# A change to a kernel

A Trainium2 kernel in raw Bass. Each change is traced through the code before it is run; then its result is given, and at the end why.

## The inputs

From the reference program:

~~~python
D_MODEL = 2048
BATCH = 1
SEQ = 512
DEPTH = 1
DEC_BATCH = 8
DEC_SEQ = 4
PAST_LEN = 4096
PAGE_SIZE = 128
HEAD_DIM = 128
N_META = 16
H_ATT = D_MODEL // 256
H_CONV = D_MODEL // 512
H_MLSTM = D_MODEL // 512
D_ATT = H_ATT * HEAD_DIM
D_CONV = H_CONV * HEAD_DIM
D_MLSTM = H_MLSTM * HEAD_DIM
D_MIX = D_ATT + D_CONV + D_MLSTM
CONV_WIDTH = 3
D_FF = 4 * D_MODEL
Q_BLOCK = 128
CHUNK = 128
D_IN = 3 * D_ATT + 3 * D_CONV + 4 * D_MLSTM + 2 * H_MLSTM
ALPHA = (2 * DEPTH) ** 0.25
BETA_INIT = (8 * DEPTH) ** -0.25
SB_SCALE = HEAD_DIM ** -0.5
SB_BIAS_INIT = -6.0
MLSTM_K_SCALE = HEAD_DIM ** -0.5
LN_EPS = 1e-5
RMS_EPS = 1e-6
kernel_name = 'hymba_sb_conv_mlstm_step'
_drawn_inputs = setup_inputs
def setup_inputs(seed: int = 0) -> dict:
    key = jax.random.key(seed)
    ks = jax.random.split(key, 23)
    f32 = jnp.float32
    n_pages = PAST_LEN // PAGE_SIZE
    n_phys = (DEC_BATCH * n_pages * 5) // 4
    def nrm(k, shape, scale=1.0):
        return jax.random.normal(k, shape, f32) * scale
    page_table = jax.random.permutation(ks[4], n_phys)[: DEC_BATCH * n_pages]
    page_table = page_table.reshape(DEC_BATCH, n_pages).astype(jnp.int32)
    return {
        'x_prompt': nrm(ks[0], (BATCH, SEQ, D_MODEL)),
        'x_sample': nrm(ks[1], (DEC_BATCH, DEC_SEQ, D_MODEL)),
        'cache_k': nrm(ks[2], (DEPTH, n_phys, PAGE_SIZE, H_ATT, HEAD_DIM)),
        'cache_v': nrm(ks[3], (DEPTH, n_phys, PAGE_SIZE, H_ATT, HEAD_DIM)),
        'page_table': page_table,
        'state_conv': nrm(ks[5], (DEPTH, DEC_BATCH, CONV_WIDTH - 1, D_CONV)),
        'state_C': nrm(ks[6], (DEPTH, DEC_BATCH, H_MLSTM, HEAD_DIM, HEAD_DIM), 0.1),
        'state_n': nrm(ks[7], (DEPTH, DEC_BATCH, H_MLSTM, HEAD_DIM), 0.1),
        'state_m': nrm(ks[8], (DEPTH, DEC_BATCH, H_MLSTM)),
        'meta_tokens': nrm(ks[9], (N_META, D_MODEL)),
        'w_in': nrm(ks[10], (DEPTH, D_MODEL, D_IN), D_MODEL ** -0.5),
        'sb_bias': SB_BIAS_INIT + nrm(ks[22], (DEPTH, H_ATT), 0.1),
        'conv_w': nrm(ks[11], (DEPTH, CONV_WIDTH, D_CONV), CONV_WIDTH ** -0.5),
        'b_i': nrm(ks[12], (DEPTH, H_MLSTM), 0.1),
        'b_f': 3.0 + nrm(ks[13], (DEPTH, H_MLSTM), 0.5),
        'g_mix': 1.0 + nrm(ks[14], (DEPTH, D_MIX), 0.05),
        'w_out': nrm(ks[15], (DEPTH, D_MIX, D_MODEL), BETA_INIT * D_MIX ** -0.5),
        'ln1_g': 1.0 + nrm(ks[16], (DEPTH, D_MODEL), 0.05),
        'ln1_b': nrm(ks[17], (DEPTH, D_MODEL), 0.02),
        'w_up': nrm(ks[18], (DEPTH, D_MODEL, D_FF), D_MODEL ** -0.5),
        'w_down': nrm(ks[19], (DEPTH, D_FF, D_MODEL), BETA_INIT * D_FF ** -0.5),
        'ln2_g': 1.0 + nrm(ks[20], (DEPTH, D_MODEL), 0.05),
        'ln2_b': nrm(ks[21], (DEPTH, D_MODEL), 0.02),
    }
def setup_inputs(seed=0):
    import zlib
    import numpy as np
    out = dict(_drawn_inputs(seed))
    spreads = {}
    factors = {'ln1_b': 2.687, 'ln2_b': 2.772}
    for name, (base, spread) in spreads.items():
        noise = np.random.default_rng([zlib.crc32(name.encode()), seed]).standard_normal(out[name].shape)
        drawn = base * np.exp(spread * noise) if base else spread * noise
        out[name] = __import__('jax').numpy.asarray(drawn.astype(out[name].dtype))
    for name, factor in factors.items():
        out[name] = (out[name] * factor).astype(out[name].dtype)
    return out
~~~

## The kernel

This version passes the check below. Parts that the changes do not touch are left out, as marked.

~~~python
import math
from contextlib import ExitStack
import concourse.bass as bass
from concourse import mybir
F32 = mybir.dt.float32
F32R = mybir.dt.float32r
I32 = mybir.dt.int32
ALU = mybir.AluOpType
ACT = mybir.ActivationFunctionType
P = 128
D = 2048
KT = D // P
KH = KT // 2
NMETA, SEQ = 16, 512
TP = NMETA + SEQ
NB, NQ = 8, 4
NS = NB * NQ
T = TP + NS
HALF = T // 2
NTT = 5
TAIL = T - 4 * P
TM = T - NMETA
HALF_M = TM // 2
TT = [(t * P, P if t < 4 else TAIL) for t in range(NTT)]
TTM = [(t * P, P if t < 4 else NS) for t in range(NTT)]
HA, HC, HM = 8, 4, 4
HD = 128
NPAGE, PAGE = 32, 128
DFF = 4 * D
SCALE = HD ** -0.5
# ... lines 31 to 35 left out
U_MQ, U_MK, U_MV, U_MO = (3 * HA + 3 * HC + i * HM for i in range(4))
U_GATE = U_MO + HM
COL_GATE = U_GATE * HD
class Chain:
    def __init__(self, eng, sem, base=0):
        self.eng, self.sem, self.base, self.n = eng, sem, base, 0
    def __call__(self, ins):
        self.n += 1
        ins.then_inc(self.sem, 1)
# ... lines 45 to 59 left out
NSTEP = 8
NR = PAGE // 32
NJ = HA // 2
ROW = HA * HD
# ... lines 64 to 103 left out
def phase_project(nc, dram, keep):
# ... lines 105 to 109 left out
    with ExitStack() as ctx:
        def sb(name, shape, dt=F32):
            return ctx.enter_context(nc.sbuf_tensor("prj_" + name, shape, dt))
# ... lines 113 to 115 left out
        def ps(name, shape):
            return ctx.enter_context(nc.psum_tensor("prj_" + name, shape, F32))
# ... lines 118 to 122 left out
        k_nat = [base[:, i * NR * ROW:(i + 1) * NR * ROW].rearrange("p (r n) -> p r n", r=NR) for i in range(2)]
# ... lines 124 to 144 left out
        x_nat = [k_nat[t // 2][:, 2 * (t % 2):2 * (t % 2) + 2, :] for t in range(4)] + [v_nat[:, 0:2, :]]
        x_nat = [x.rearrange("p a n -> p (a n)") for x in x_nat]
        G = ps("G", [P, 4, 512])
        S = ps("S", [P, 2, 512])
        O, X = ps("O", [P, 512]), ps("X", [P, 512])
        BANKS = [G[:, i, :] for i in range(4)] + [S[:, 0, :], S[:, 1, :], O[:, :], X[:, :]]
# ... lines 151 to 185 left out
        def _(sp):
# ... lines 187 to 189 left out
            for t, (t0, r) in enumerate(TT):
# ... lines 191 to 193 left out
                elif t < 4:
                    sp.dma_start(x_nat[t], xp[t0 - NMETA:t0 - NMETA + P, :]).then_inc(x_in[t], 16)
                else:
                    sp.dma_start(x_nat[4][0:NMETA, :], xp[SEQ - NMETA:SEQ, :]).then_inc(x_in[4], 16)
                    sp.dma_start(x_nat[4][NMETA:TAIL, :], xs).then_inc(x_in[4], 16)
            def load_v(m):
                if value_before(m) is not None:
                    sp.wait_ge(av_done, value_before(m) + 1)
                elif m >= LAST:
# ... lines 203 to 262 left out
        def _(po):
            G_ = nc.gpsimd
# ... lines 265 to 274 left out
            for quarter in range(4):
                ins = G_.iota(lane[32 * quarter:32 * (quarter + 1), :], pattern=[[0, NB * NSTEP]], base=0, channel_multiplier=1)
            ins.then_inc(consts, 1)
# ... lines 278 to 281 left out
            G_.tensor_tensor(key_rows[:, :], page_of_row[:, :], lane[:, :], ALU.add).then_inc(consts, 1)
# ... lines 283 to 292 left out
            for n in range(NB * NSTEP):
# ... lines 294 to 297 left out
                G_.indirect_dma_start(out=flat(k_nat[n % 2][:, :, :]), out_offset=None, in_=cache,
# ... lines 299 to 306 left out
            G_.affine_select(out=same, in_=same, compare_op=ALU.is_ge, fill=0.0, base=0, pattern=[[-NQ, TAIL // NQ], [0, NQ]],
                             channel_multiplier=1).then_inc(consts, 1)
            po.wait_ge(consts, 8)
            G_.affine_select(out=same, in_=same, compare_op=ALU.is_ge, fill=0.0, base=NQ - 1, pattern=[[NQ, TAIL // NQ], [0, NQ]],
# ... lines 311 to 314 left out
            G_.affine_select(out=mask_tail[:, 512:T], in_=mask_tail[:, 512:T], compare_op=ALU.is_gt, fill=0.0, base=0,
                             pattern=[[-1, TAIL]], channel_multiplier=1)
# ... lines 317 to 321 left out
        def _(pe):
# ... lines 323 to 337 left out
            def product_of(n, u, j, nk, width, k0, first, end):
# ... lines 339 to 341 left out
                for half in range(2):
                    cols = half_columns(u, half)
                    out = G[:, 2 * j + half, 0:cols.stop - cols.start]
# ... lines 345 to 434 left out
        def _(ac):
# ... lines 436 to 451 left out
            def evac(u):
# ... lines 453 to 457 left out
                banks = G[:, 2 * (u % 2):2 * (u % 2) + 2, 0:(T - at) // 2]
                if u < HA:
                    A(qs[:, u, :], G[:, 2 * (u % 2) + 1, HALF_M - NS:HALF_M], ACT.Copy)
# ... lines 461 to 464 left out
                if U_MO <= u < U_GATE:
                    ins = A(out, banks, ACT.Sigmoid)
                else:
                    ins = A(out, banks, ACT.Copy, scale=(SCALE if U_MK <= u < U_MV else 1.0))
                ins.then_inc(evac_done, 1)
# ... lines 470 to 473 left out
            def queries(b):
# ... lines 475 to 479 left out
                for quarter in range(4):
                    for db in range(4):
# ... lines 482 to 484 left out
                        ins = A(out, qs[32 * db:32 * (db + 1), :, NQ * b:NQ * (b + 1)].rearrange("p (j g) q -> p j g q", g=2), ACT.Copy)
                ins.then_inc(q_done, 1)
# ... lines 487 to 544 left out
        def _(dv):
# ... lines 546 to 563 left out
            def k_transpose(k):
# ... lines 565 to 567 left out
                V.transpose(flat(kT[:, :, :, :, :].rearrange("p r h b i -> p r (h b i)")), flat(k_nat[k % 2][:, :, :]))\
                    .then_inc(kt_done, 1)
            def kept(b, half):
                dv.wait_ge(p_done, 2 * b + half + 1)
                out = left[:, 1:513] if half else left[:, 513:1025]
                step(V.tensor_scalar(out, prob[:, 512 * half:512 * (half + 1)][:, ::-1], -1.0, 1.0, ALU.mult, ALU.add))
# ... lines 574 to 583 left out
            def take_output(b):
                dv.wait_ge(oT_ps, b + 1)
                for g in range(2):
                    src = X[:, g * HD:(g + 1) * HD].rearrange("p (j c) -> p j c", j=NJ)[:, :, NQ * g:NQ * (g + 1)]
                    ins = V.tensor_copy(o_dec[:, g:HA:2, NQ * b:NQ * (b + 1)], src)
                ins.then_inc(o_taken, 1)
# ... lines 590 to 592 left out
            def gates_before_log():
                dv.wait_ge(gate_in, 80)
                V.tensor_scalar(ig, ig, bi, None, ALU.add)
                step(V.tensor_scalar(f, f, bf, None, ALU.add))
# ... lines 597 to 599 left out
            def gates_scanned():
# ... lines 601 to 603 left out
                step(V.tensor_tensor_scan(cf, m_run, lf, 0.0, ALU.mult, ALU.add))
                V.tensor_copy(x1, ig)
                V.tensor_copy(f, lf)
                step(V.tensor_tensor(seg_tmp, seg(lf), m0, ALU.add))
                V.scalar_tensor_tensor(x1[:, 0:1], lf[:, 0:1], 0.0, ig[:, 0:1], ALU.add, ALU.max)
# ... lines 609 to 611 left out
                step(V.tensor_tensor_scan(m_run, f, x1, 0.0, ALU.add, ALU.max))
# ... lines 613 to 616 left out
                for q in range(NQ):
                    ins = V.tensor_tensor(f[:, q:NS:NQ], seg(fade, q), m0, ALU.add)
                ins.then_inc(gate_dve, 1)
            def gate_columns():
                dv.wait_ge(gate_ps, 1)
                for n, out in enumerate((b_col, e_col)):
                    V.tensor_copy(out[:, 0:4, :], S[:, 0, 64 * n:64 * n + 4 * HM].rearrange("p (t m) -> p t m", t=4))
                    V.tensor_copy(out[0:TAIL, 4, :], S[0:TAIL, 0, 64 * n + 4 * HM:64 * n + 5 * HM])
# ... lines 625 to 645 left out
def phase_mix(nc, dram, keep, rest):
# ... lines 647 to 649 left out
    with ExitStack() as ctx:
        def sb(name, shape, dt=F32):
            return ctx.enter_context(nc.sbuf_tensor("mix_" + name, shape, dt))
        def sem(name):
            return ctx.enter_context(nc.semaphore("mix_" + name))
        def ps(name, shape):
            return ctx.enter_context(nc.psum_tensor("mix_" + name, shape, F32))
# ... lines 657 to 666 left out
        attnT4 = sb("attnT4", [P, NTT, TAIL])
        own = sb("own", [P, NS])
        mask_tail, mask_lt = keep["mask_tail"], keep["mask_lt"]
        mask_le, mask_tail_le = sb("mask_le", [P, P]), sb("mask_tail_le", [TAIL, TAIL])
        tn = sb("tn", [TAIL, HA])
# ... lines 672 to 674 left out
        gap_col, bias_not = sb("gap_col", [TAIL, 1]), sb("bias_not", [P, HA])
        bias_tail, bias_tail_not = sb("bias_tail", [TAIL, HA]), sb("bias_tail_not", [TAIL, HA])
        convw = sb("convw", [P, HC, 3])
        cnew = sb("cnew", [P, HC, 2 + 2 * NB])
        cout = sb("cout", [2 + 2 * NB, HC * HD])
        n0nat = sb("n0nat", [NB, HM, HD])
        n0T = sb("n0T", [P, HM, NB])
        csT = sb("csT", [P, HC, 2 * NB])
        cstate = sb("cstate", [2 * NB, HC * HD])
        sext = sb("sext", [P, NB * (2 + NQ)])
        uext, y = sb("uext", [P, T]), sb("y", [P, T])
        qsc = sb("qsc", [P, NB, TAIL])
        c0 = [sb(f"c0{i}", [P, NB, HD]) for i in range(2)]
        c0T = sb("c0T", [P, NB, HD + 1])
        m_row, sbc = sb("m_row", [P, HM, T]), sb("sbc", [P, HM, NS])
        wide = [TP, TP - P, TP - 2 * P, TP - 3 * P, TAIL]
        first = [sum(wide[0:k]) for k in range(NTT)]
        w_all = [shared[:, i * sum(wide):(i + 1) * sum(wide)] for i in range(2)]
        ws_all = shared[:, 2 * sum(wide):3 * sum(wide)]
        w = [[x[:, first[k]:first[k] + wide[k]] for k in range(NTT)] for x in w_all]
        ws = [ws_all[:, first[k]:first[k] + wide[k]] for k in range(NTT)]
        vn = [sb(f"vn{i}", [P, NTT, HD + 1]) for i in range(2)]
        kn = [kvn[i][:, 1, :, :] for i in range(2)]
        hn, vwp = kvn[0][:, 0, :, :], kvn[1][:, 0, :, :]
        vws = sb("vws", [TAIL, NB, HD])
        dens, inv = sb("dens", [P, NTT]), sb("inv", [P, NTT])
        cpr, npr, nsm = sb("cpr", [P, HD]), sb("npr", [1, HD]), sb("nsm", [NB, HD])
        sq = [x[:, 0:TM] for x in att[0] + att[1]] + [m_row[:, i, 0:TM] for i in range(HM)] + [x[:, 0:TM] for x in mls[0][2:4]]
        sd, rs = [mls[0][0][:, 0:HALF_M], keep["sd_late"]], mls[0][1][:, 0:HALF_M]
        pick = sb("pick", [P, 63])
        ident_r = sb("ident_r", [P, P], F32R)
        rs_hi, rs_lo = sb("rs_hi", [P, HALF_M], F32R), sb("rs_lo", [P, HALF_M], F32R)
        eps = sb("eps", [P, 1])
        G = [ps(f"G{i}", [P, 2, 512]) for i in range(2)]
        B4, B5, B6, B7 = (ps(f"B{i}", [P, 512]) for i in range(4, 8))
        S45 = [B4, B5]
        AT = [G[0][:, i, :] for i in range(2)]
# ... lines 712 to 717 stand in the diff
        c0_in = [sem(f"c0_in{i}") for i in range(2)]
        kv_out = [sem(f"kv_out{i}") for i in range(2)]
        mls_in = [sem(f"mls_in{i}") for i in range(2)]
        (small_in, state_in, consts, w_in, state_ps, state_taken, cols_taken, rows_in, kvT_done, kv_act, s_done, p_done, a_done,
         aT_ps, aT_done, o_ps, o_free, tail_done, dve, act, pool, cnew_ps, cout_done, conv_done,
         c0_ps, c0_copied, sml_ps, w_done, qsc_done, num_ps, den_done, hn_done, h_ps, h_done, vw_done,
         cp_ps, cs_ps, head_done, e_arg, e_done, m_out, sq_done, sq_ps, sd_done, rs_done, bc_ps,
         norm_done, w_hi0) = (sem(x) for x in (
             "small_in state_in consts w_in state_ps state_taken cols_taken rows_in kvT_done kv_act s_done p_done a_done "
             "aT_ps aT_done o_ps o_free tail_done dve act pool cnew_ps cout_done conv_done "
             "c0_ps c0_copied sml_ps w_done qsc_done num_ps den_done hn_done h_ps h_done vw_done "
             "cp_ps cs_ps head_done e_arg e_done m_out sq_done sq_ps sd_done rs_done bc_ps "
             "norm_done w_hi0").split())
        SPREAD = (G[1][:, 0, :], G[1][:, 1, :], B5, B6)
        SQ_ORDER = (*range(11), 12, 13, 14, 11, 15)
        GROUP_AT = [max(SQ_ORDER.index(h) for h in range(4 * i, 4 * i + 4)) + 1 for i in range(KT // 4)]
        nc.clear_and_free_semaphores(keep["prj_sems"])
        block = ctx.enter_context(nc.Block(no_gpsimd_drain=True))
        HALVES = [slice(0, HALF_M), slice(HALF_M, TM)]
        ORDER = (4, 3, 2, 1, 0)
        ML_ORDER = (0, 4, 1, 2, 3)
        ITEMS = NTT * HA
        @block.sync
        def _(sp):
            sp.dma_start(cstate[:, :], dram["state_conv"][0].rearrange("b j d -> (b j) d")).then_inc(state_in, 16)
            sp.dma_start(n0nat[:, :, :], dram["state_n"][0]).then_inc(state_in, 16)
            def load_att(h):
                if h >= 4:
                    sp.wait_ge(s_done, NTT * (h - 1))
                for j, u in enumerate((U_Q, U_K, U_V)):
                    sp.dma_start(att[h % 2][j][:, :], prj[u + h]).then_inc(att_in[h % 2], 16)
            def load_cnv(c):
                if c >= 2:
                    sp.wait_ge(conv_done, c - 1)
# ... lines 752 to 771 left out
            for m in range(HM):
                sp.dma_start(m_row[:, m, :], every_partition(rows[m, 0:T], T)).then_inc(rows_in, 16)
                sp.dma_start(sbc[:, m, :], every_partition(rows[m, T:T + NS], NS)).then_inc(rows_in, 16)
# ... lines 775 to 785 left out
        def _(pe):
# ... lines 787 to 794 left out
            def natural(v_T, k_T, v_bank, k_bank, tails):
                for t in range(4):
                    tr(v_bank[:, t * P:(t + 1) * P], v_T[:, t * P:(t + 1) * P], ident[:, :])
                for n, src in enumerate((v_T, k_T)):
                    tr(tails[0:TAIL, n * P:(n + 1) * P], src[:, 4 * P:T], ident[:, :])
# ... lines 800 to 802 left out
            def scores(i):
# ... lines 804 to 806 left out
                if n == 0:
# ... lines 808 to 811 left out
                    for bank, keys in ((S45[0], slice(0, 4 * P)), (S45[1], slice(4 * P, T))):
                        last = mm(bank[0:TAIL, 0:keys.stop - keys.start], q_T[:, 4 * P:T], k_T[:, keys], start=True, stop=True)
# ... lines 814 to 818 left out
            def turn(i):
# ... lines 820 to 825 left out
                if n == 0:
                    pe.wait_ge(kv_act, h + 1)
                    mm(B6[:, 320:320 + NS], along_row(tn[0:TAIL, h:h + 1], P), ident[0:TAIL, NMETA:TAIL], start=True, stop=True)
# ... lines 829 to 832 left out
            def weigh(i):
# ... lines 834 to 841 left out
                elif n == 1:
                    pe.wait_ge(state_taken, 1)
                out = B6[:, 256:256 + TAIL] if t == 4 else B7[:, t * P:(t + 1) * P]
# ... lines 845 to 849 left out
            for i in range(ITEMS + 3):
# ... lines 851 to 857 left out
                if i < ITEMS and n == 0:
# ... lines 859 to 861 left out
                    natural(v_T, k_T, KV[0], KV[1], B6)
# ... lines 863 to 866 left out
            def begin(m):
# ... lines 868 to 871 left out
                natural(v_T, k_T, KV[0], KV[1], B6)
            def similar(m, k):
                q_T, k_T, v_T, o_T = mls[m % 2]
                k0, kr = TT[k]
                if k == 0:
                    mm(SCORE[0], k_T[:, 0:P], q_T[:, 0:512], start=True, stop=True)
                    return mm(B5[:, 0:NMETA], k_T[:, 0:P], q_T[:, 512:TP], start=True, stop=True)
# ... lines 879 to 885 left out
            def gather(m):
                if m > 0:
                    pe.wait_ge(head_done, m)
                pe.wait_ge(w_done, NTT * (m + 1))
                v = vn[m % 2]
                for t, (t0, r) in enumerate(TT):
                    if t < 4:
                        for k in range(t + 1):
                            k0 = TT[k][0]
                            mm(N[t], ws[k][:, t0 - k0:t0 - k0 + P], v[:, k, :], start=(k == 0), stop=(k == t))
                    else:
                        mm(N[4][0:TAIL, :], ws[4][0:TAIL, :], v[0:TAIL, 4, :], start=True, stop=False)
                        for k in range(4):
                            k0 = TT[k][0]
                            mm(N[4][0:NMETA, :], ws[k][:, t0 - k0:t0 - k0 + NMETA], v[:, k, :], start=False, stop=False)
                pe.wait_ge(qsc_done, m + 1)
                pe.wait_ge(c0_copied, m + 1)
                for b in range(NB):
                    last = mm(N[4][0:TAIL, :], qsc[:, b, :], c0T[:, b, :], start=False, stop=(b == NB - 1))
                last.then_inc(num_ps, 1)
            def turn_head(m):
                pe.wait_ge(hn_done, m + 1)
                for t, (t0, r) in enumerate(TT):
                    last = tr(H4 if t == 4 else B7[:, t0:t0 + r], hn[0:r, t, :], ident[0:r, 0:r])
                last.then_inc(h_ps, 1)
            def update_prompt(m):
                k_nat, wm = kn[m % 2], w[m % 2]
                pe.wait_ge(vw_done, m + 1)
                pe.wait_ge(h_done, m + 1)
                for k in range(NTT):
                    kr = NMETA if k == 4 else P
                    mm(B7[:, 0:P], vwp[0:kr, k, :], k_nat[0:kr, k, :], start=(k == 0), stop=(k == 4))
                for k in range(NTT):
                    kr = NMETA if k == 4 else P
                    last_col = TP - 1 - TT[k][0]
# ... lines 921 to 932 stand in the diff
                    last = mm(G[1][32 * j:32 * (j + 1), c, 0:HALF_M], pick[:, 31 - i:63 - i],
                              sq[(4 * i + j) % len(sq)][:, c * HALF_M:(c + 1) * HALF_M], start=(i == 0), stop=(i == KT // 4 - 1))
                if c == 1:
                    last.then_inc(sq_ps, 1)
            for m in range(HM):
                begin(m)
                similar(m, 0)
                similar(m, 4).then_inc(sml_ps, 1)
                if m > 0:
                    turn_head(m - 1)
                pe.wait_ge(kv_act, HA + m + 1)
                similar(m, 1).then_inc(sml_ps, 1)
                if m > 0:
                    update_prompt(m - 1)
                pe.wait_ge(w_done, NTT * m + 1)
                similar(m, 2).then_inc(sml_ps, 1)
# ... lines 949 to 955 stand in the diff
                    pe.wait_ge(c0_copied, HM)
                    for c in range(2):
                        pick_heads(0, c)
                gather(m)
# ... lines 960 to 968 stand in the diff
            last.then_inc(cnew_ps, 1)
            pe.wait_ge(sd_done, 2)
            pe.wait_ge(rs_done, 2)
# ... lines 972 to 982 stand in the diff
            step = Chain(ac, act)
            def sigmoid(i):
                h, n = divmod(i, NTT)
                t = ORDER[n]
                r = TT[t][1]
                w = T if t == 4 else (t + 1) * P
                ac.wait_ge(s_done, i + 1)
                if i >= 2:
                    ac.wait_ge(a_done, i - 1)
                if i >= 3:
                    ac.wait_ge(aT_ps, i - 2)
                seen, kept = prob[i % 2][0:r, :], attn[i % 3][0:r, :]
                if t == 4:
                    bias, bias_off = bias_tail[:, h:h + 1], bias_tail_not[:, h:h + 1]
                    A(seen[:, 4 * P:T], S45[1][0:r, 0:TAIL], ACT.Sigmoid, bias=bias8[0:r, h:h + 1], scale=SCALE)
                    A(seen[:, 0:4 * P], S45[0][0:r, 0:4 * P], ACT.Sigmoid, bias=bias, scale=SCALE)
                    ins = A(kept[:, 0:4 * P], S45[0][0:r, 0:4 * P], ACT.Sigmoid, bias=bias_off, scale=-SCALE)
                else:
                    bank = S45[(t + 1) % 2]
                    ins = A(seen[:, 0:w], bank[0:r, 0:w], ACT.Sigmoid, bias=bias8[0:r, h:h + 1], scale=SCALE)
                    if w > P:
                        ins = A(kept[:, 0:w - P], bank[0:r, 0:w - P], ACT.Sigmoid, bias=bias_not[0:r, h:h + 1], scale=-SCALE)
                ins.then_inc(p_done, 1)
            def copy_aT(i):
                h, n = divmod(i, NTT)
                t = ORDER[n]
                r = TT[t][1]
                bank = AT[i % 2]
                ac.wait_ge(aT_ps, i + 1)
                if t == 4:
                    if h > 0:
                        ac.wait_ge(o_ps, NTT * (h - 1) + 1)
                    A(attnT4[:, 0:4, :], bank[:, 0:4 * r].rearrange("p (k r) -> p k r", k=4), ACT.Copy)
                    A(attnT4[0:r, 4, :], bank[0:r, 4 * r:5 * r], ACT.Copy).then_inc(aT_done, 1)
                else:
                    if i >= 3:
                        ac.wait_ge(o_ps, i - 1 if n >= 3 else i - 2)
                    A(attnT[n % 2][:, 0:t + 1, :], bank[:, 0:(t + 1) * P].rearrange("p (k r) -> p k r", k=t + 1),
# ... lines 1021 to 1023 left out
            for i in range(ITEMS + 3):
# ... lines 1025 to 1029 left out
                if i < ITEMS and n == 0:
# ... lines 1031 to 1037 left out
                    A(out[0:TAIL, :, 4, :], B6[0:TAIL, 0:2 * HD].rearrange("p (n d) -> p n d", n=2), ACT.Copy).then_inc(kv_act, 1)
# ... lines 1039 to 1053 left out
            for m in range(HM):
                v, k_nat, wm = vn[m % 2], kn[m % 2], w[m % 2]
                ac.wait_ge(kvT_done, HA + m + 1)
                if m >= 2:
                    ac.wait_ge(cs_ps, m - 1)
# ... lines 1059 to 1061 left out
                A(v[0:TAIL, 4, 0:HD], B6[0:TAIL, 0:HD], ACT.Copy)
                A(k_nat[:, 0:4, :], KV[1][:, :].rearrange("p (t d) -> p t d", t=4), ACT.Copy)
                A(k_nat[0:TAIL, 4, :], B6[0:TAIL, HD:2 * HD], ACT.Copy).then_inc(kv_act, 1)
# ... lines 1065 to 1082 left out
                for n in range(2):
                    ins = A(c0T[:, 4 * n:4 * n + 4, 0:HD], KV[n].rearrange("p (b v) -> p b v", b=4), ACT.Copy)
                ins.then_inc(c0_copied, 1)
                ac.wait_ge(e_done, NTT * (m + 1))
                ac.wait_ge(kv_act, HA + m + 1)
                ac.wait_ge(w_done, NTT * m + 2)
                if m > 0:
                    ac.wait_ge(cs_ps, m)
# ... lines 1091 to 1096 left out
                for b in range(NB):
                    col = NMETA + NQ * b + NQ - 1
                    ins = A(vws[:, b, :], v[0:TAIL, 4, 0:HD], ACT.Copy, scale=wm[4][0:TAIL, col:col + 1])
                ins.then_inc(vw_done, 1)
# ... lines 1101 to 1112 left out
                for t, (t0, r) in enumerate(TT):
                    ins = A(hn[0:r, t, :], N[t][0:r, 0:HD], ACT.Copy, scale=inv[0:r, t:t + 1])
                ins.then_inc(hn_done, 1)
# ... lines 1116 to 1118 left out
            for c in range(2):
                A(sd[c], G[1][:, c, 0:HALF_M], ACT.Sqrt, scale=1.0 / HD, bias=eps[:, 0:1]).then_inc(sd_done, 1)
# ... lines 1121 to 1125 left out
        def _(dv):
# ... lines 1127 to 1130 left out
            step(V.tensor_scalar(gap_col[:, :], mask_tail[:, 0:1], 1e30, -1e30, ALU.mult, ALU.add))
            step(V.tensor_scalar(bias_tail[:, :], bias8[0:TAIL, :], gap_col[:, :], None, ALU.add))
# ... lines 1133 to 1138 left out
            def stick(i):
# ... lines 1140 to 1147 left out
                step(V.tensor_scalar(a[:, own_keys], p[:, own_keys], -1.0, 1.0, ALU.mult, ALU.add))
# ... lines 1149 to 1153 left out
            for i in range(ITEMS + 4):
# ... lines 1155 to 1161 left out
                if n == 3 and h < HA:
                    dv.wait_ge(o_ps, NTT * h + 1)
                    step(V.tensor_tensor(own[:, :], o_dec[:, h, :], B6[:, 320:320 + NS], ALU.mult))
                    V.tensor_copy(hT[:, h, 512:TP], B6[:, 256:256 + NMETA])
                    V.tensor_tensor(hT[:, h, TP:T], own[:, :], B6[:, 256 + NMETA:256 + TAIL], ALU.add).then_inc(tail_done, 1)
            us = sext[:, :].rearrange("p (b j) -> p b j", b=NB)
            step(V.memset(uext[:, 0:2], 0.0))
            def convolve(c):
# ... lines 1170 to 1178 left out
                for j in range(3):
# ... lines 1180 to 1183 left out
                    else:
                        V.scalar_tensor_tensor(y[:, 0:TP], uext[:, j:j + TP], tap, y[:, 0:TP], ALU.mult, ALU.add)
                        step(V.scalar_tensor_tensor(ys, us[:, :, j:j + NQ], tap, ys, ALU.mult, ALU.add))
                V.tensor_tensor(hT[:, HA + c, :], bc[:, :], y[:, :], ALU.mult).then_inc(conv_done, 1)
            def arguments(m, places):
                for n in places:
# ... lines 1190 to 1192 left out
                    V.tensor_scalar(w[m % 2][k][0:kr, :], m_row[0:kr, m, k0:end], b_col[0:kr, k, m:m + 1], 0.0, ALU.add, ALU.min)\
                        .then_inc(e_arg, 1)
            def weights(m, n):
# ... lines 1196 to 1203 left out
                dv.wait_ge(sml_ps, 4 * m + max(n, 1))
                if k == 0:
                    V.tensor_tensor(out[:, 0:512], wk[:, 0:512], SCORE[0], ALU.mult)
                    ins = V.tensor_tensor(out[:, 512:TP], wk[:, 512:TP], B5[:, 0:NMETA], ALU.mult)
                else:
                    ins = V.tensor_tensor(out[0:kr, :], wk[0:kr, :], SCORE[k][0:kr, :], ALU.mult)
                ins.then_inc(w_done, 1)
            def old_state(m):
                q_T = mls[m % 2][0]
                dv.wait_ge(mls_in[m % 2], 64 * (m // 2 + 1))
                diag = qsc[:, 0, NMETA:NMETA + NQ]
                diag = bass.AP(diag.tensor, diag.offset, [diag.ap[0], [TAIL + NQ, NB], [1, NQ]])
                V.tensor_tensor(diag, q_T[:, TP:T].rearrange("p (b q) -> p b q", b=NB),
                                sbc[:, m, :].rearrange("p (b q) -> p b q", b=NB), ALU.mult)
                V.tensor_copy(c0T[:, :, HD], n0T[:, m, :]).then_inc(qsc_done, 1)
            def denominators(m):
                dv.wait_ge(num_ps, m + 1)
                V.tensor_copy(dens[:, 0:3], G[0][:, 0, HD:3 * (HD + 1):HD + 1])
                V.tensor_copy(dens[:, 3:4], N[3][:, HD:HD + 1])
                step(V.tensor_copy(dens[0:TAIL, 4:5], N[4][0:TAIL, HD:HD + 1]))
                step(V.tensor_scalar(inv[:, :], dens[:, :], -1.0, None, ALU.mult))
                step(V.tensor_tensor(dens[:, :], dens[:, :], inv[:, :], ALU.max))
                V.tensor_tensor(dens[:, 0:4], dens[:, 0:4], e_col[:, 0:4, m], ALU.max)
                step(V.tensor_tensor(dens[0:TAIL, 4:5], dens[0:TAIL, 4:5], e_col[0:TAIL, 4, m:m + 1], ALU.max))
                V.reciprocal(inv[:, :], dens[:, :]).then_inc(den_done, 1)
            def gate_head(m):
                o_T = mls[m % 2][3]
                dv.wait_ge(h_ps, m + 1)
                V.tensor_tensor(hT[:, HA + HC + m, 0:512], B7[:, :], o_T[:, 0:512], ALU.mult)
                V.tensor_tensor(hT[:, HA + HC + m, 512:T], H4, o_T[:, 512:T], ALU.mult).then_inc(h_done, 1)
            def update_prompt(m):
                dv.wait_ge(cp_ps, m + 1)
                if m > 0:
                    dv.wait_ge(m_out, 64 * m)
# ... lines 1238 to 1251 stand in the diff
            for m in range(HM):
                if m == 0:
                    dv.wait_ge(aT_ps, ITEMS - 1)
                arguments(m, range(NTT) if m == 0 else range(2, NTT))
                weights(m, 0)
                if m > 0:
                    gate_head(m - 1)
                weights(m, 1)
                weights(m, 2)
                if m > 0:
                    update_prompt(m - 1)
                weights(m, 3)
# ... lines 1264 to 1270 stand in the diff
                denominators(m)
# ... lines 1272 to 1290 stand in the diff
            step = Chain(po, pool)
            same = mask_tail_le[:, :].rearrange("p (g j) -> p g j", j=NQ)
            step(G_.memset(mask_tail_le[:, :], 1.0))
            step(G_.affine_select(out=same, in_=same, compare_op=ALU.is_ge, fill=0.0, base=0,
                                  pattern=[[-NQ, TAIL // NQ], [0, NQ]], channel_multiplier=1))
            step(G_.affine_select(out=same, in_=same, compare_op=ALU.is_ge, fill=0.0, base=NQ - 1,
                                  pattern=[[NQ, TAIL // NQ], [0, NQ]], channel_multiplier=-1))
            step(G_.memset(mask_tail_le[0:NMETA, 0:NMETA], 1.0))
            step(G_.affine_select(out=mask_tail_le[:, :], in_=mask_tail_le[:, :], compare_op=ALU.is_ge, fill=0.0, base=0,
                                  pattern=[[1, TAIL]], channel_multiplier=-1))
            step(G_.memset(mask_le[:, :], 1.0))
            step(G_.affine_select(out=mask_le[:, :], in_=mask_le[:, :], compare_op=ALU.is_ge, fill=0.0, base=0,
                                  pattern=[[1, P]], channel_multiplier=-1))
            po.sem_inc(consts, 1)
            G_.memset(ones[:, :], 1.0).then_inc(consts, 1)
            with nc.allow_non_contiguous_dma("a few hundred words"):
                po.dma_start(g_mix[:, :], dram["g_mix"][0].rearrange("(k p) -> p k", p=P)).then_inc(small_in, 16)
                for c in range(HC):
                    po.dma_start(convw[:, c, :], dram["conv_w"][0, :, c * P:(c + 1) * P].rearrange("j p -> p j"))\
                        .then_inc(small_in, 16)
            G_.memset(eps[:, :], RMS_EPS).then_inc(consts, 1)
            G_.memset(pick[:, :], 0.0).then_inc(consts, 1)
            po.wait_ge(consts, 4)
            G_.memset(pick[:, 31:32], 1.0).then_inc(consts, 1)
            for h in range(HA):
                po.wait_ge(kv_act, h + 1)
                for n, name in ((1, "k"), (0, "v")):
                    prompt, sample = dram[name + "_prompt"][0, 0], dram[name + "_sample"][0]
                    src = kvn[h % 2]
                    po.dma_start(prompt[0:512, h, :].rearrange("(t p) d -> p t d", p=P), src[:, n, 0:4, :]).then_inc(kv_out[h % 2], 16)
                    po.dma_start(prompt[512:TP, h, :], src[0:NMETA, n, 4, :]).then_inc(kv_out[h % 2], 16)
                    po.dma_start(sample[:, :, h, :].rearrange("b q d -> (b q) d"), src[NMETA:TAIL, n, 4, :]).then_inc(kv_out[h % 2], 16)
            for m in range(HM):
                if m == HM - 1:
                    po.wait_ge(cout_done, 1)
                    po.dma_start(dram["conv_prompt"][0, 0], cout[0:2, :]).then_inc(m_out, 16)
                    po.dma_start(dram["conv_sample"][0].rearrange("b j d -> (b j) d"), cout[2:2 + 2 * NB, :]).then_inc(m_out, 16)
                po.wait_ge(head_done, m + 1)
# ... lines 1329 to 1337 left out
def twice(bank):
    return bass.AP(bank.tensor, bank.offset, [bank.ap[0], [0, 2], bank.ap[1]])
# ... lines 1340 to 1352 left out
def phase_out(nc, dram, keep, big):
# ... lines 1354 to 1356 left out
    with ExitStack() as ctx:
# ... lines 1358 to 1370 left out
        def sem(name):
            return ctx.enter_context(nc.semaphore("out_" + name))
# ... lines 1373 to 1381 left out
        G = big["G"]
        R, SQ = G[3], G[2]
        SPREAD = [x[:, i, 0:HALF_M] for x in (R, SQ) for i in range(2)]
# ... lines 1385 to 1424 left out
        def _(po):
            G_ = nc.gpsimd
            G_.memset(eps[:, 1:2], LN_EPS).then_inc(consts, 1)
            for c, cols in enumerate(HALVES):
                for n in range(KT - 1):
# ... lines 1430 to 1432 left out
                    if n == 0:
                        ins = G_.tensor_copy(total[:, cols], y[:, 0, cols])
                    else:
                        po.wait_ge(total_done, (KT - 1) * c + n)
                        ins = G_.tensor_tensor(total[:, cols], total[:, cols], y[:, n, cols], ALU.add)
                    ins.then_inc(total_done, 1)
        @block.tensor
        def _(pe):
# ... lines 1441 to 1445 left out
            def unit(j):
# ... lines 1447 to 1450 left out
                for k in range(KT):
                    last = third(G[j % 2][:, c, 0:HALF_M], j % 2, k, c, k == 0, k == KT - 1)
                last.then_inc(unit_done, 1)
            def over_features(bank, rows, c, start, stop):
                return mm(bank[:, c, 0:HALF_M], ones[:, :], rows[:, HALVES[c]], start=start, stop=stop)
            def spread(h):
                if h >= len(SPREAD):
                    pe.wait_ge(norm_done, h - len(SPREAD) + 1)
                row = along_row(ident_r[:, root_row(h):root_row(h) + 1], P)
                mm(SPREAD[h % len(SPREAD)], row, root_hi[:, :], start=True, stop=False)
                mm(SPREAD[h % len(SPREAD)], row, root_lo[:, :], start=False, stop=True).then_inc(bc_ps, 1)
# ... lines 1462 to 1478 left out
            for n, k in enumerate(HEADS):
                pe.wait_ge(hl_done, n + 1)
                last = third(G[0][:, 0, 0:HALF_M], 0, k, 0, n == 0, n == KT - 1)
# ... lines 1482 to 1495 left out
            for m in range(2):
# ... lines 1497 to 1499 left out
                for k in range(KT):
                    third(G[m][:, 0, 0:HALF_M], m, k, 0, k == 0, k == KT - 1)
# ... lines 1502 to 1505 left out
            for k in range(KT):
                pe.wait_ge(hl_done, 3 * KT + k + 1)
                for m in range(2):
                    last = third(G[m][:, 1, 0:HALF_M], m, k, 1, k == 0, k == KT - 1)
# ... lines 1510 to 1583 left out
        def _(dv):
# ... lines 1585 to 1596 left out
            def residual(j):
# ... lines 1598 to 1601 left out
                step(V.scalar_tensor_tensor(out, xr[j % 2][:, 0, :], ALPHA, G[j % 2][:, c, 0:HALF_M], ALU.mult, ALU.add))
                V.scalar_tensor_tensor(out, xr[j % 2][:, 1, :], ALPHA, out, ALU.mult, ALU.add).then_inc(y_done, 1)
            def from_centre(n, c):
# ... lines 1605 to 1608 left out
                V.tensor_tensor(out[:, HALVES[c]], y[:, n, HALVES[c]], centre[:, HALVES[c]], ALU.add).then_inc(c_done, 1)
            def accumulate(n, c):
                dv.wait_ge(c2_done, KT * c + n + 1)
                if n > 0:
                    dv.wait_ge(acc_done, (KT - 1) * c + n)
                    V.tensor_tensor(squares[:, HALVES[c]], squares[:, HALVES[c]], sq[n % 4][:, HALVES[c]], ALU.add).then_inc(acc_done, 1)
# ... lines 1615 to 1631 left out
            def subtract_mean(k, c):
                x = y[:, k, HALVES[c]]
                V.tensor_tensor(x, x, shift[:, HALVES[c]], ALU.add).then_inc(sub_done, 1)
# ... lines 1635 to 1643 left out
            for j in range(NPASS - 1):
# ... lines 1645 to 1658 left out
                for h in second_half(j):
                    x = hT[:, h, HALVES[1]]
                    dv.wait_ge(bc_ps, h + 1)
                    V.scalar_tensor_tensor(x, x, g_mix[:, h:h + 1], SPREAD[h % len(SPREAD)], ALU.mult, ALU.mult).then_inc(norm_done, 1)
# ... lines 1663 to 1702 left out
def phase_ff(nc, dram, keep, big):
    xh, xl, raw, ring_h, ring_l, y, G = (big[x] for x in ("xh", "xl", "raw", "ring_h", "ring_l", "y", "G"))
# ... lines 1705 to 1717 left out
    with ExitStack() as ctx:
        def sem(name):
            return ctx.enter_context(nc.semaphore("ff_" + name))
# ... lines 1721 to 1755 left out
        X = [[G[2 * i + d // 2][:, d % 2, :] for d in range(DOWN)] for i in range(2)]
# ... lines 1757 to 1826 left out
        def banks_of(g):
            return [G[2 * (g % 2) + i // 2][:, i % 2, 0:W] for i in range(4)]
# ... lines 1829 to 1832 left out
        def _(sp):
# ... lines 1834 to 1918 left out
            for v in range(NVISIT - 1):
# ... lines 1920 to 1938 left out
                elif more and 3 <= p < 3 + early:
# ... lines 1940 to 1979 left out
        def _(pe):
# ... lines 1981 to 1985 left out
            def up_plain():
                for n, q in enumerate(BY_FREE):
# ... lines 1988 to 1991 left out
                    for c in range(2):
                        for k in range(KH):
                            last = third(G[m][:, c, 0:HALF_M], ring_h[n % RING][:, k, :], ring_l[n % RING][:, k, :], HI[2 * h + c][:, k, :],
                                         LO[2 * h + c][:, k, :], h == 0 and k == 0, h == 1 and k == KH - 1)
                    last.then_inc(up_done, 1)
            def down_first():
                for d in range(DOWN):
# ... lines 1999 to 2003 left out
                    for i in range(4):
# ... lines 2005 to 2007 left out
                        for c, cols in enumerate(HALVES):
                            for k in range(FB):
                                last = third(G[2 + t % 2][:, c, 0:HALF_M], w_hi[:, k, i * P:(i + 1) * P], w_lo[:, k, i * P:(i + 1) * P],
                                             uh[:, k, cols], ul[:, k, cols], k == 0, k == FB - 1)
                        last.then_inc(down_ps, 1)
            def seven(g):
                banks, wide = banks_of(g), g < NUP
                v = g - NUP
                for n, (role, x) in enumerate(PRODUCTS):
                    pe.wait_ge(lo_done, base_of(g) + n + 1)
                    if n == 0:
                        if g == 0:
                            pe.wait_ge(copied, 4)
                        elif g == 1:
                            pe.wait_ge(y_done, FIRST_ADDS)
                        elif g < NUP + 2:
# ... lines 2024 to 2027 left out
                    elif wide and n in (3, 5, 6):
                        pe.wait_ge(copied, 4 + 4 * g + {3: 1, 5: 3, 6: 4}[n])
                    elif n in (3, 5, 6):
# ... lines 2031 to 2060 left out
            def down_last(base):
# ... lines 2062 to 2064 left out
                for t in range(NT):
                    if t >= 2:
                        pe.wait_ge(end_dve, DVE_AT[f"centre {t - 2}"])
                    for d in range(DOWN):
# ... lines 2069 to 2073 left out
                        bank = X[t % 2][d]
                        for k in range(FB):
                            mm(bank, uh_end[:, 1 - k, tokens(t)], w_hi[:, k, :], start=(k == 0), stop=False)
                            mm(bank, ul_end[:, 1 - k, tokens(t)], w_hi[:, k, :], start=False, stop=False)
                            mm(bank, uh_end[:, 1 - k, tokens(t)], w_lo[:, k, :], start=False, stop=False)
                        for j in range(4):
                            last = mm(bank[:, j * P:(j + 1) * P], y[:, 4 * d + j, tokens(t)], ident_a, start=False, stop=(j == 3))
# ... lines 2081 to 2095 left out
        def _(ac):
            A = nc.scalar.activation
            def high(n, src, wide=True):
                if n >= FIRST + RING:
                    ac.wait_ge(up_done, n - FIRST - RING + DOWN + 1)
                elif n >= DOWN + RING:
                    ac.wait_ge(down_ps, 4 * (n - DOWN - RING + 1))
                elif n >= RING:
                    ac.wait_ge(up_done, n - RING + 1)
                A(ring(ring_h, n, wide), src, ACT.Copy).then_inc(hi_done, 1)
            def take(m, out):
                A(two(out), G[m][:, :, 0:HALF_M], ACT.Copy).then_inc(copied, 1)
# ... lines 2108 to 2140 left out
            def copy(out, bank, g, n):
                ac.wait_ge(up_done, product_at(g, n))
                A(out, bank, ACT.Copy).then_inc(copied, 1)
# ... lines 2144 to 2200 left out
            some = part_sum[:, 64:96]
            A(select.rearrange("p (a n) -> p a n", a=4), bass.AP(some.tensor, some.offset, [some.ap[0], [0, 4], some.ap[1]]),
# ... lines 2203 to 2217 left out
        def _(dv):
# ... lines 2219 to 2224 left out
            def add_first(t):
                dv.wait_ge(down_ps, t + 1)
                out = two(y[:, first_tile(t), :])
                V.scalar_tensor_tensor(out, G[2 + t % 2][:, :, 0:HALF_M], 1.0 / ALPHA, out, ALU.mult, ALU.add).then_inc(y_done, 1)
            def combine(out, in0, in1, op):
                V.tensor_tensor(out, in0, in1, op).then_inc(sum_done, 1)
            def accumulate(out, in1):
                V.tensor_tensor(out, out, in1, ALU.add).then_inc(added, 1)
# ... lines 2233 to 2255 left out
            def first_sum(g):
                dv.wait_ge(sum_done, sums_of(g) + 2)
                combine(weights_of(g, 0), weights_of(g, 0), weights_of(g, 3), ALU.add)
# ... lines 2259 to 2267 left out
            for kp in range(4):
# ... lines 2269 to 2276 left out
                combine(b, a, part(0, kp), ALU.add)
# ... lines 2278 to 2340 left out
            def to_y(out, src):
                V.scalar_tensor_tensor(out, src, 1.0 / ALPHA, out, ALU.mult, ALU.add).then_inc(y_done, 1)
# ... lines 2343 to 2389 left out
            def statistics(t, banks):
                for d in banks:
                    dv.wait_ge(down_ps, KT + DOWN * t + d + 1)
                    ins = V.bn_stats(stats[:, d, :], X[t % 2][d])
                return ins
# ... lines 2395 to 2397 left out
            def centre(t):
                s = 4 * (t % 2)
                dv.wait_ge(end_dve, DVE_AT[f"moments {t}"])
                for i in range(2):
                    last = V.scalar_tensor_tensor(
                        out[t][:, 2 * WIDE * i:2 * WIDE * (i + 1)].rearrange("p (a n) -> p a n", a=2), G[2 * (t % 2) + i][:, :, :], mv[:, s:s + 1],
# ... lines 2404 to 2409 left out
            def shift(t):
# ... lines 2411 to 2413 left out
                V.scalar_tensor_tensor(out[t], out[t], mv[:, s + 2:s + 3], offset, ALU.mult, ALU.add).then_inc(end_dve, 1)
# ... lines 2415 to 2422 left out
            V.scalar_tensor_tensor(mv_s[:, 3:4], mv_s[:, 2:3], mv_s[:, 2:3], mv_s[:, 1:2], ALU.mult, ALU.add).then_inc(end_dve, 1)
# ... lines 2424 to 2433 left out
            V.tensor_tensor(out_s, out_s, offset_s, ALU.add).then_inc(end_dve, 1)
# ... lines 2435 to 2448 left out
            for d, cols in enumerate(QUARTERS):
                dv.wait_ge(end_dve, DVE_AT[f"centre 3.{d}"])
                V.scalar_tensor_tensor(out[3][:, cols], out[3][:, cols], mv[:, 6:7], offset[:, cols], ALU.mult, ALU.add).then_inc(end_dve, 1)
        @block.gpsimd
        def _(po):
            G_ = nc.gpsimd
            def made_sum(out, in0, in1, op):
                G_.tensor_tensor(out, in0, in1, op).then_inc(sums_made, 1)
            for b in range(1, NUP + 1):
# ... lines 2458 to 2460 left out
                elif b > 2:
# ... lines 2462 to 2465 left out
                made_sum(sum_of(b, "T2"), sum_of(b, "T3"), block_u(b, 0, 0), ALU.add)
# ... lines 2467 to 2470 left out
            for i in range(2):
                G_.tensor_tensor(part_sum[:, NS * i:NS * (i + 1)], ident[:, 2 * NS * i:2 * NS * i + NS], ident[:, 2 * NS * i + NS:2 * NS * (i + 1)],
                                 ALU.add).then_inc(end_pool, 1)
            po.wait_ge(end_pool, POOL_AT["half 1"])
            G_.tensor_tensor(part_sum[:, 2 * NS:3 * NS], part_sum[:, 0:NS], part_sum[:, NS:2 * NS], ALU.add).then_inc(end_pool, 1)
def phase_mlp(nc, dram, keep):
    with ExitStack() as ctx:
# ... lines 2478 to 2488 left out
        big["G"] = [ctx.enter_context(nc.psum_tensor(f"big_G{i}", [P, 2, 512], F32)) for i in range(4)]
# ... lines 2490 to 2499 left out
def program(nc, dram):
    with ExitStack() as ctx:
        def sb(name, shape, dt=F32):
            return ctx.enter_context(nc.sbuf_tensor(name, shape, dt))
# ... lines 2504 to 2509 left out
        keep = {
# ... lines 2511 to 2514 left out
            "mask_tail": base[0:TAIL, mask_at:mask_at + T], "mask_lt": base[:, mask_at + T:mask_at + T + P],
# ... lines 2516 to 2548 left out
~~~

## The check

Each version is built for the chip and then run in the instruction-level simulator with its race detector on. The run must end, and the outputs must be finite and agree with the reference within bounds. A version can fail by a data race, a semaphore race, a deadlock, NaN or inf, wrong values, a read of memory that it has not written, or a refusal by the build. The simulator fills memory that was never written with NaN and refuses most reads of bytes that still belong to an earlier tile. The race detector takes semaphore waits and drains, with what follows from them, as order. Queue order serves between TensorE's matmuls and transposes, except in the row-tile case below; on another engine it does not order a compute instruction's write after an earlier compute instruction's read, whatever the distance. It also counts as data races, when nothing orders them, two engines on one PSUM bank and 32-partition quadrant, reads included; two matmuls from different row tiles of one tiling mode into one bank and quadrant; and two Pool instructions in which different Q7 cores both read or both write the same 16 partitions, the cores being counted from each operand's start partition. A wait on an engine's compute instruction covers its earlier compute instructions. Most reads of SBUF or PSUM bytes last written under another tensor's name are refused, padding included.

## Change 1, to the kernel above

~~~diff
--- before.py
+++ after.py
@@ -712,6 +712,13 @@
         KV = [G[1][:, i, :] for i in range(2)]
         N = [G[0][:, t // 3, t % 3 * (HD + 1):(t % 3 + 1) * (HD + 1)] for t in range(NTT)]
         H4 = G[0][:, 1, 2 * (HD + 1):2 * (HD + 1) + TAIL]
+        BEFORE = 6
+        def new_state(m, b):
+            if m < HM - 1 or b >= BEFORE:
+                bank = G[0][:, b // 4 if m < HM - 1 else 0, :]
+            else:
+                bank = (B5, B6)[b // 4]
+            return bank[:, b % 4 * P:(b % 4 + 1) * P]
         SCORE = [B4[:, 0:512], B6[:, 0:wide[1]], B4[:, 0:wide[2]], B5[:, 0:wide[3]], B5[:, 64:64 + TAIL]]
         att_in = [sem(f"att_in{i}") for i in range(2)]
         cnv_in = [sem(f"cnv_in{i}") for i in range(2)]
@@ -921,12 +928,11 @@
                     mm(B7[0:1, P:2 * P], wm[k][0:kr, last_col:last_col + 1], k_nat[0:kr, k, :], start=(k == 0), stop=(k == 4))
                 mm(B7[0:NB, 2 * P:3 * P], wm[4][0:TAIL, NMETA + NQ - 1:TAIL:NQ], k_nat[0:TAIL, 4, :], start=True, stop=True)\
                     .then_inc(cp_ps, 1)
-            def update_samples(m):
+            def update_samples(m, some=range(NB)):
                 k_nat = kn[m % 2]
-                for b in range(NB):
-                    last = mm(G[0][:, b // 4, b % 4 * P:(b % 4 + 1) * P], vws[:, b, :], k_nat[0:TAIL, 4, :],
-                              start=True, stop=True)
-                last.then_inc(cs_ps, 1)
+                for b in some:
+                    last = mm(new_state(m, b), vws[:, b, :], k_nat[0:TAIL, 4, :], start=True, stop=True)
+                return last
             def pick_heads(i, c):
                 pe.wait_ge(sq_done, GROUP_AT[i])
                 for j in range(4):
@@ -949,7 +955,7 @@
                 pe.wait_ge(w_done, NTT * m + 2)
                 similar(m, 3).then_inc(sml_ps, 1)
                 if m > 0:
-                    update_samples(m - 1)
+                    update_samples(m - 1).then_inc(cs_ps, 1)
                 turn_state(m)
                 if m == HM - 1:
                     pe.wait_ge(consts, 5)
@@ -960,9 +966,14 @@
             for i in (1, 2):
                 for c in range(2):
                     pick_heads(i, c)
+            pe.wait_ge(vw_done, HM)
+            pe.wait_ge(w_done, NTT * HM)
+            update_samples(HM - 1, range(2))
             turn_head(HM - 1)
+            update_samples(HM - 1, range(2, BEFORE)).then_inc(cs_ps, 1)
             for c in range(2):
                 pick_heads(KT // 4 - 1, c)
+            update_samples(HM - 1, range(BEFORE, NB)).then_inc(cs_ps, 1)
             update_prompt(HM - 1)
             for c in range(HC):
                 last = tr(B4[0:2 + 2 * NB, c * P:(c + 1) * P], cnew[:, c, :], ident[:, :])
@@ -972,11 +983,11 @@
             for h in range(KT):
                 if h >= len(SPREAD):
                     pe.wait_ge(norm_done, h - len(SPREAD) + 1)
+                elif h == 2:
+                    pe.wait_ge(head_done, HM)
                 out, row = SPREAD[h % len(SPREAD)][:, 0:HALF_M], root_row(h)
                 mm(out, along_row(ident_r[:, row:row + 1], P), rs_hi[:, :], start=True, stop=False)
                 mm(out, along_row(ident_r[:, row:row + 1], P), rs_lo[:, :], start=False, stop=True).then_inc(bc_ps, 1)
-                if h == len(SPREAD) - 1:
-                    update_samples(HM - 1)
         @block.scalar
         def _(ac):
             A = nc.scalar.activation
@@ -1238,14 +1249,13 @@
                 V.tensor_copy(cpr[:, :], B7[:, 0:P])
                 V.tensor_copy(npr[:, :], B7[0:1, P:2 * P])
                 V.scalar_tensor_tensor(nsm[:, :], n0nat[:, m, :], dec8[:, m:m + 1], B7[0:NB, 2 * P:3 * P], ALU.mult, ALU.add)
-            def update_samples(m):
-                dv.wait_ge(cs_ps, m + 1)
+            def update_samples(m, some=range(NB)):
                 state = c0[m % 2]
-                for b in range(NB):
+                for b in some:
                     last = NQ * b + NQ - 1
-                    ins = V.scalar_tensor_tensor(state[:, b, :], state[:, b, :], sbc[:, m, last:last + 1],
-                                                 G[0][:, b // 4, b % 4 * P:(b % 4 + 1) * P], ALU.mult, ALU.add)
-                ins.then_inc(head_done, 1)
+                    ins = V.scalar_tensor_tensor(state[:, b, :], state[:, b, :], sbc[:, m, last:last + 1], new_state(m, b),
+                                                 ALU.mult, ALU.add)
+                return ins
             dv.wait_ge(consts, 1)
             dv.wait_ge(rows_in, 32 * HM)
             dv.wait_ge(small_in, 16 * (1 + HC))
@@ -1264,7 +1274,8 @@
                 weights(m, 4)
                 old_state(m)
                 if m > 0:
-                    update_samples(m - 1)
+                    dv.wait_ge(cs_ps, m)
+                    update_samples(m - 1).then_inc(head_done, 1)
                 if m + 1 < HM:
                     arguments(m + 1, range(2))
                 convolve(m)
@@ -1272,19 +1283,21 @@
             dv.wait_ge(w_hi0, 1)
             V.tensor_tensor(wl0[:, :, :], w_raw[:, 0, :, :], wh0[:, :, :].bitcast(F32), ALU.subtract)
             gate_head(HM - 1)
+            dv.wait_ge(cs_ps, HM)
+            update_samples(HM - 1, range(BEFORE))
             dv.wait_ge(sd_done, 1)
             V.reciprocal(rs, sd[0]).then_inc(rs_done, 1)
             dv.wait_ge(rs_done, 1)
             dv.wait_ge(sd_done, 3)
             V.tensor_tensor(rs_lo[:, :], rs, rs_hi[:, :].bitcast(F32), ALU.subtract).then_inc(rs_done, 1)
+            dv.wait_ge(cs_ps, HM + 1)
             update_prompt(HM - 1)
+            update_samples(HM - 1, range(BEFORE, NB)).then_inc(head_done, 1)
             for h in range(KT):
                 x = hT[:, h, NMETA:NMETA + HALF_M]
                 dv.wait_ge(bc_ps, h + 1)
                 V.scalar_tensor_tensor(x, x, g_mix[:, h:h + 1], SPREAD[h % len(SPREAD)][:, 0:HALF_M], ALU.mult, ALU.mult)\
                     .then_inc(norm_done, 1)
-                if h == len(SPREAD) - 1:
-                    update_samples(HM - 1)
         @block.gpsimd
         def _(po):
             G_ = nc.gpsimd
~~~

### Trace

1. Hunks in order.
 (a) `new_state(m, b)`: for m < 3 the old places in G[0]. For m = 3, b 0-3 go to B5 columns 0-511, b 4-5 to B6 columns 0-255, and b 6-7 to G[0] bank 0 columns 256-511.
 (b) PE `update_samples` takes `some` and returns its last matmul without an increment.
 (c) Loop call for m-1 adds `.then_inc(cs_ps, 1)`.
 (d) PE tail: waits on `vw_done` 4 and `w_done` 20, b 0-1, `turn_head(3)`, b 2-5 with `cs_ps`, the last `pick_heads` group, b 6-7 with `cs_ps`, then `update_prompt(3)`.
 (e) Spread loop: `elif h == 2` waits `head_done` 4; the old update after h = 3 goes.
 (f) DVE `update_samples` loses its wait and increment.
 (g) DVE loop call gets them back.
 (h) DVE tail: `cs_ps` 4 and b 0-5 after `gate_head(3)`; `cs_ps` 5, `update_prompt(3)`, b 6-7, `head_done`; the old call in the spread loop goes.

2. Shapes of (a). T = 560, TAIL = 48, HALF_M = 272. `(B5, B6)[b // 4]` with b ≤ 5 gives index 0 or 1. Columns are b % 4 × 128: b = 0 gives 0-127, b = 3 gives 384-511, b = 4 and 5 give B6 0-127 and 128-255. For b = 6 and 7, `b // 4 if m < HM - 1 else 0` gives bank 0, columns 256-383 and 384-511. Every output is [128, 128] fp32 within one bank. For m = 2, b = 7 gives bank 1, columns 384-511, as before. The DVE instruction has one PSUM input, an SBUF tensor and an SBUF pointer scalar, so it stays within the one PSUM tensor input that the Trainium skill's PSUM page allows.

3. Semaphore `cs_ps`, run by hand. The loop increments at m = 1, 2, 3 give 1, 2, 3. The tail gives 4 after b = 5 and 5 after b = 7. DVE in the loop waits `cs_ps, m` with m = 1..3, the same as the old `m + 1` applied to m-1. The tail waits HM = 4 and HM + 1 = 5. All increments come from PE in order, and the Trainium skill's TensorE page says matmuls complete in program order, so 4 means that b 0-5 have landed. ACT's printed waits reach 3 at most (`cs_ps, m` with m = 3; `m - 1` is 2). Whether a left-out line waits for `cs_ps` 4 in its old sense is not visible.

4. Does the early b 0-1 write into B5 meet a reader? B5's last contents are SCORE[3], SCORE[4] and the 16 columns for k = 0, read by DVE `weights`. Its increments come per place: five per head, 20 in all, and `pe.wait_ge(w_done, NTT * HM)` requires all of them. DVE then runs `old_state`, `update_samples(2)` on G[0], `convolve(3)` on SBUF in the printed lines, and `denominators` on G[0]. B5 is free.

5. B6 has two kinds of reader: SCORE[1] through `weights`, covered by the same 20, and ACT's copies of the `natural` tails, ending in `kv_act`. PE waits `kv_act, HA + m + 1` before `similar(3, 1)`, much earlier in its own queue. B6 is free as well. The attention uses of B6 (`own`, `turn`) lie before the mLSTM loop.

6. Operands of the moved matmuls: `vws[:, b, :]` and `k_nat[0:TAIL, 4, :]` of kn[1]. ACT writes vws for m = 3 and increments `vw_done` on the last one, and `pe.wait_ge(vw_done, HM)` reads 4. kn[1] was copied under `kv_act` 12, which PE already awaited. Could ACT overwrite vws afterwards? m = 3 is its last head in the printed loop, so no.

7. Deadlock at the new PE waits? ACT's `vw_done` 4 needs `e_done` 20, `kv_act` 12, `w_done` 17 and `cs_ps` 3; all are produced before PE's tail or by engines not waiting on that tail. `w_done` 20 needs `sml_ps` 16, given by `similar(3, 3)`. `gather(3)` already waits `w_done` 20, so that wait is a repeat. `turn_head(3)` needs `hn_done` 4, from ACT after `den_done`, from DVE after `num_ps` 4, which `gather(3)` gave. No cycle.

8. G[0] bank 0 for b 6-7: this overlaps N[2], columns 258-386, and the last two columns of N[1], and shares the bank with N[0]. Readers are DVE `denominators` and ACT's hn copies. PE passed `pe.wait_ge(hn_done, m + 1)` in `turn_head(3)` before these matmuls; ACT's final hn increment covers its reads, and ACT's copies use `inv`, made under `den_done`, so DVE's dens reads precede too. At that time DVE may be reading H4 in `gate_head(3)`. H4 is `G[0][:, 1, 258:306]`, bank 1, a different bank. That explains the forced 0. PE waits for no `h_done` here and, on bank 0, needs none.

9. While DVE reads B5 and B6 for b 0-5, what does PE write? `pick_heads` writes G[1]; b 6-7 go to G[0] bank 0; `update_prompt(3)` writes B7 after `h_done` 4; the cnew transposes write B4. Spread h = 0 and 1 write G[1][:, 0] and G[1][:, 1], after `sd_done` 2. Spread h = 2 writes B5 and is held by `pe.wait_ge(head_done, HM)`. h = 3 writes B6 behind the same wait in the same queue. For h ≥ 4 the `norm_done` branch applies: h = 4 needs 1, h = 6 needs 3.

10. `head_done`: loop values 1, 2, 3; the fourth comes on b = 7, after b 0-5 and `update_prompt(3)` on the same engine. Pool's `head_done, 4` therefore covers c0[1], cpr, npr and nsm. DVE reaches it before it needs `bc_ps` 1, so PE at h = 2 does not wait on something that waits on PE.

11. DVE tail walked: `gate_head(3)` gives `h_done` 4; then `cs_ps` 4, from PE after `turn_head(3)`; six updates; `sd_done` 1, from ACT after `sq_ps`, from PE's last group. PE's last group needs `sq_done` 16, whose head 15 needs `gate_head(3)`, already issued ahead. `cs_ps` 5 follows that group. `cp_ps` 4 follows `update_prompt(3)`, needing `h_done` 4. PE's `rs_done` 2 comes before DVE's `cs_ps` 5 wait. `m_out` 192 concerns heads 0-2 (Pool's count is left out) and stands where it stood. The chain closes.

12. Accumulation state: `pick_heads` keeps a group open in G[1] across the inserted matmuls of b 0-5. A start flag clears bits only in its own bank, and the inserted ones go to B5, B6 and G[0]. Several single-shot groups share B5, but none accumulates afterwards, so clearing bits does no harm. The N groups in G[0] bank 0 were stopped and read.

13. Row tiles: the inserted matmuls contract 48 rows from partition 0. In B5 and B6 earlier PE writers contracted 128 rows and were finished and read before, by `w_done`; the later spread is held by `head_done`. In G[0] bank 0 the reads behind `hn_done` separate them. No PE pair relies on queue order alone.

14. c0[1] in place: each b is read and written by one instruction on its own slice. The scalar column of `sbc` is unchanged; c0's load precedes through `turn_state(3)` and `cs_ps`. The removed wait in DVE `update_samples` reappears at each of the three calls.

15. Weighing: no fault found in the printed lines. The riskiest new access is b 6-7 in the N bank while H4 may still be read; the bank choice 0 together with `pe.wait_ge(hn_done, m + 1)` closes it. Next is spread h = 2 over B5, closed by `pe.wait_ge(head_done, HM)`. The remaining doubt is a left-out wait on `cs_ps` 4. The forecast is a pass.

Verdict before the run: it passes the check (chance of passing: 88 in 100).

### Result

The version passed the check. It also gave the right result on a Trainium2 chip.

## Why change 1 passed

A near version failed with a data race:

~~~text
PsumBankConflict: PSUM bank conflict (core 0): PE WRITE(mix_B6) and the earlier DVE READ(mix_B6) both use PSUM bank 6, partitions 0-31, and nothing orders them: the earlier instruction is DVE instruction #716 and engine PE is only synchronized with DVE instructions through #710.
[cut]
~~~

From that version to this one:

~~~diff
--- before.py
+++ after.py
@@ -715,5 +715,8 @@
         BEFORE = 6
         def new_state(m, b):
-            bank = G[0][:, b // 4, :] if m < HM - 1 else (B5, B6)[b // 4]
+            if m < HM - 1 or b >= BEFORE:
+                bank = G[0][:, b // 4 if m < HM - 1 else 0, :]
+            else:
+                bank = (B5, B6)[b // 4]
             return bank[:, b % 4 * P:(b % 4 + 1) * P]
         SCORE = [B4[:, 0:512], B6[:, 0:wide[1]], B4[:, 0:wide[2]], B5[:, 0:wide[3]], B5[:, 64:64 + TAIL]]
~~~

The easiest place to break is the bank for b 6-7 of the last head. PE issues those two matmuls after the last `pick_heads` group, while DVE may still be in `update_samples(HM - 1, range(BEFORE))`, reading b 4-5 from B6. Nothing printed makes PE wait for those reads: `head_done` 4 comes only after b 7.

The near version's `(B5, B6)[b // 4]` puts b 6-7 in B6, columns 256-511. The message names PE writing `mix_B6` against DVE instruction #716, with PE synchronized only through #710. Only the place of b 6-7 differs between the two versions, so the pair is a b 6 or b 7 write against a b 4 or b 5 read. Disjoint columns do not help: the message and the PSUM page both apply the rule per bank and quadrant.

Here `if m < HM - 1 or b >= BEFORE:` sends b 6-7 to G[0] bank 0. Its earlier readers, the DVE denominators and ACT's `hn` copies, lie behind `pe.wait_ge(hn_done, m + 1)` in `turn_head`. H4 is in bank 1, and its reads in `gate_head(HM - 1)` come before the last of the 16 squares that the last `pick_heads` group waits for. The spread's return to B5 and B6 is held by `pe.wait_ge(head_done, HM)`.

The trace in hindsight. The forecast was right. Step 9 decided it: it asked what PE writes while DVE reads B5 and B6, and found b 6-7 in G[0] bank 0; step 8 closed that bank. Step 15 ranks the H4 risk first, while the near run failed on B6. Step 8's "At that time DVE may be reading H4 in `gate_head(3)`" is false and conflicts with step 11: `GROUP_AT[3]` is 16, so PE issues b 6-7 only after the square of head 15, which needs `gate_head(3)`. A read of H4 still under way therefore does not explain the forced 0.

Step 13 is false twice. "earlier PE writers contracted 128 rows": the attention matmul into `B6[:, 320:320 + NS]` takes `tn[0:TAIL, h:h + 1]`, 48 rows. "No PE pair relies on queue order alone": b 2 and b 3 follow each other into B5 with no wait between; they share one row start, so queue order serves.

The pass settles steps 3 and 15's doubt about a hidden `cs_ps` 4 wait, for the simulator. Step 11's link from `gate_head` to `sq_done` rested on left-out lines.

To carry over. When PSUM work is split so that a consumer starts on the first part, check that the later part's writes avoid every bank and quadrant still being read, disjoint columns included, or wait for those reads.
